# A change to a kernel

A Trainium2 kernel in raw Bass. Each change is traced through the code before it is run; then its result is given, and at the end why.

## The inputs

From the reference program:

~~~python
D_MODEL = 1024
BATCH = 1
SEQ = 512
DEPTH = 1
DEC_BATCH = 8
DEC_SEQ = 16
PAST_LEN = 128
CHUNK = 64
ROPE_THETA = 10000.0
NORM_EPS = 1e-6
NEG_INF = -1e30
Q_BLOCK = 128
MLA_HEADS = 8
MLA_NOPE = 64
MLA_ROPE = 32
MLA_V = 64
MLA_QK = MLA_NOPE + MLA_ROPE
Q_LORA = 384
KV_LORA = 256
MLA_SCALE = MLA_QK ** -0.5
SWA_HEADS = 8
SWA_KV_HEADS = 2
SWA_GROUP = SWA_HEADS // SWA_KV_HEADS
SWA_HEAD_DIM = 64
WINDOW = 128
WINDOW_CHUNKS = WINDOW // CHUNK
BAND = (WINDOW_CHUNKS + 1) * CHUNK
SWA_BUF = WINDOW
SWA_SCALE = SWA_HEAD_DIM ** -0.5
N_BRANCH = 2
BRANCH_WIDTH = MLA_HEADS * MLA_V
D_FF = -(-8 * D_MODEL // (3 * 256)) * 256
IN_SPLITS = (Q_LORA, KV_LORA, MLA_ROPE,
             SWA_HEADS * SWA_HEAD_DIM, SWA_KV_HEADS * SWA_HEAD_DIM, SWA_KV_HEADS * SWA_HEAD_DIM,
             N_BRANCH * D_MODEL)
IN_WIDTH = sum(IN_SPLITS)
kernel_name = "chunk_causal_mla_swa_gated_hybrid_step"
_drawn_inputs = setup_inputs
def setup_inputs(seed: int = 0) -> dict:
    key = jax.random.key(seed)
    ks = jax.random.split(key, 24)
    f32 = jnp.float32
    def nrm(k, shape, scale=1.0):
        return jax.random.normal(k, shape, f32) * scale
    def gain(k, dim):
        return 1.0 + 0.1 * jax.random.normal(k, (DEPTH, dim), f32)
    return {
        "x_prompt": nrm(ks[0], (BATCH, SEQ, D_MODEL)),
        "x_sample": nrm(ks[1], (DEC_BATCH, DEC_SEQ, D_MODEL)),
        "cache_mla_ckv": nrm(ks[2], (DEPTH, DEC_BATCH, PAST_LEN, KV_LORA)),
        "cache_mla_kpe": nrm(ks[3], (DEPTH, DEC_BATCH, PAST_LEN, MLA_ROPE)),
        "cache_swa_k": nrm(ks[4], (DEPTH, DEC_BATCH, SWA_BUF, SWA_KV_HEADS, SWA_HEAD_DIM)),
        "cache_swa_v": nrm(ks[5], (DEPTH, DEC_BATCH, SWA_BUF, SWA_KV_HEADS, SWA_HEAD_DIM)),
        "g_pre_mix": gain(ks[6], D_MODEL),
        "w_in": nrm(ks[7], (DEPTH, D_MODEL, IN_WIDTH), D_MODEL ** -0.5),
        "g_q": gain(ks[8], Q_LORA),
        "w_uq": nrm(ks[9], (DEPTH, Q_LORA, MLA_HEADS * MLA_QK), Q_LORA ** -0.5),
        "g_kv": gain(ks[10], KV_LORA),
        "w_ukv": nrm(ks[11], (DEPTH, KV_LORA, MLA_HEADS, MLA_NOPE + MLA_V), KV_LORA ** -0.5),
        "swa_sinks": nrm(ks[12], (DEPTH, SWA_HEADS)),
        "w_branch": nrm(ks[13], (DEPTH, N_BRANCH, BRANCH_WIDTH, D_MODEL), BRANCH_WIDTH ** -0.5),
        "w_out": nrm(ks[14], (DEPTH, D_MODEL, D_MODEL), D_MODEL ** -0.5),
        "g_post_mix": gain(ks[15], D_MODEL),
        "g_pre_ffn": gain(ks[16], D_MODEL),
        "w_gate_up": nrm(ks[17], (DEPTH, D_MODEL, 2 * D_FF), D_MODEL ** -0.5),
        "w_down": nrm(ks[18], (DEPTH, D_FF, D_MODEL), D_FF ** -0.5),
        "g_post_ffn": gain(ks[19], D_MODEL),
    }
def setup_inputs(seed=0):
    import zlib
    import numpy as np
    out = dict(_drawn_inputs(seed))
    spreads = {}
    factors = {'swa_sinks': 8.0}
    for name, (base, spread) in spreads.items():
        noise = np.random.default_rng([zlib.crc32(name.encode()), seed]).standard_normal(out[name].shape)
        drawn = base * np.exp(spread * noise) if base else spread * noise
        out[name] = __import__('jax').numpy.asarray(drawn.astype(out[name].dtype))
    for name, factor in factors.items():
        out[name] = (out[name] * factor).astype(out[name].dtype)
    return out
~~~

## The kernel

This version passes the check below. Parts that the changes do not touch are left out, as marked.

~~~python
from contextlib import ExitStack
import numpy as np
import concourse.bass as bass
from concourse import mybir
F32 = mybir.dt.float32
F32R = mybir.dt.float32r
BF16 = mybir.dt.bfloat16
ALU = mybir.AluOpType
ACT = mybir.ActivationFunctionType
AX_X = mybir.AxisListType.X
P = 128
D = 1024
SEQ = 512
STREAMS = 8
FRAMES = 16
PAST = 128
CHUNK = 64
TOK = SEQ + STREAMS * FRAMES
TILES = TOK // P
HALF = TOK // 2
KD = D // P
HEADS = 8
NOPE, ROPE, VDIM = 64, 32, 64
QK = NOPE + ROPE
QL, KVL = 384, 256
HD = 64
KV_HEADS = 2
MIX_COLS = 1440
IN_CHUNK = 480
DFF = 2816
KF = DFF // P
EPS = 1e-6
MLA_SCALE = QK ** -0.5
SWA_SCALE = HD ** -0.5
KEYS = PAST + FRAMES
C_KV, C_PE, C_QS, C_KS, C_VS = QL, QL + KVL, QL + KVL + ROPE, 1184, 1312
IN0, G0, G1, BR0, WO0, GU0, DN0 = 0, 12, 20, 28, 36, 44, 88
SLOTS = DN0 + KF
TURNS = [(kind, t) for t in range(TILES) for kind in ("qlat", "ckv", "qs")]
# ... lines 40 to 61 stand in the diff
    if kind == "ckv":
        return "dve"
    if kind == "qs":
        return "act"
    return "act" if n % 2 else "dve"
def job_counts():
    act = dve = 0
    out = []
    for kind, n in JOBS:
        who = job_engine(kind, n)
        act += who != "dve"
        dve += who != "act"
        out.append((act, dve))
    return out
JOB_COUNTS = job_counts()
NCH = SEQ // CHUNK
UNITS = []
for n in range(4):
    UNITS += [("mla_s", n, 0), ("mla_p", 3, n)]
for n in range(4):
    UNITS += [("mla_p", 2, n), ("swa_s", n, 0)]
for n in range(4):
    UNITS += [("mla_p", 1, n), ("mla_p", 0, n)]
NU = len(UNITS)
def group_key(unit):
    return unit[0], 0 if unit[0] == "swa_s" else unit[1]
KEYS_IN_ORDER = [group_key(u) for u in UNITS]
FIRST_OF = [KEYS_IN_ORDER.index(KEYS_IN_ORDER[n]) == n for n in range(NU)]
LAST_OF = [KEYS_IN_ORDER[n] not in KEYS_IN_ORDER[n + 1:] for n in range(NU)]
ENDED = [KEYS_IN_ORDER[n] for n in range(NU) if LAST_OF[n]]
GROUP = [ENDED.index(key) for key in KEYS_IN_ORDER]
NGROUPS = len(ENDED)
GROUP_KIND = {g: key[0] for g, key in enumerate(ENDED)}
# ... lines 95 to 175 left out
def rope_tables():
    half = HD // 2
    inv = np.float32(10000.0) ** (-np.arange(half, dtype=np.float32) / np.float32(half))
    pos = np.concatenate([np.arange(SEQ), PAST + np.arange(STREAMS * FRAMES) % FRAMES]).astype(np.float32)
# ... lines 180 to 183 left out
def build_layer(nc, x_prompt, x_sample, cache_mla_ckv, cache_mla_kpe, cache_swa_k, cache_swa_v,
# ... lines 185 to 249 left out
    h_part = {(half, part): area(f"h_part{half}{part}", [P, 4, HALF], 10240 + 1280 * (2 * half + part))
              for half in range(2) for part in range(2)}
# ... lines 252 to 269 left out
    qs_Ts = area("qs_Ts", [P, STREAMS, 4, FRAMES], 29728)
# ... lines 271 to 279 left out
    ckv_Ta = area("ckv_Ta", [P, 2, STREAMS, KEYS], 37536)
    kpe_Ta = area("kpe_Ta", [P, STREAMS, KEYS], 39840)
    k_Ta = area("k_Ta", [P, STREAMS, KEYS], 40992)
    c_kpe = area("c_kpe", [P, STREAMS, ROPE], 42144)
    c_v = area("c_v", [P, STREAMS, P], 42400)
    c_ckv = area("c_ckv", [P, STREAMS, KVL], 15360)
    ckv_new = area("ckv_new", [P, STREAMS, KVL], 17408)
    c_k = area("c_k", [P, STREAMS, P], 19456)
    q_T = area("q_T", [P, HEADS, SEQ], 0)
    q_Ts = area("q_Ts", [P, STREAMS, HEADS, FRAMES], 4096)
    k_T = area("k_T", [P, HEADS, SEQ], 5120)
    v_new = area("v_new", [P, STREAMS, P], 9216)
    v_p = area("v_p", [P, 4, SEQ], 20480)
    qabs = area("qabs", [P, 2, STREAMS, HEADS, FRAMES], 22528)
# ... lines 294 to 296 left out
    qs_Tz = area("qs_Tz", [P, STREAMS, 2, 4, FRAMES], 33440)
# ... lines 298 to 300 left out
    os_lo = area("os_lo", [P, 4, TOK], 12800, F32R)
# ... lines 302 to 354 left out
    with ExitStack() as ctx:
        ps = ctx.enter_context(nc.psum_tensor("ps", [P, 8, 512], F32))
# ... lines 357 to 386 left out
        ct_full, ct_rdy, cv_done, co_hi, co_lo = (sem(n) for n in ("ct_full", "ct_rdy", "cv_done", "co_hi", "co_lo"))
# ... lines 388 to 418 left out
        def job_emptied(eng, j):
            who = job_engine(*JOBS[j])
            act, dve = JOB_COUNTS[j]
            if who == "act":
                eng.wait_ge(job_act, act)
            else:
                eng.wait_ge(job_dve, dve)
        def job_scale(kind):
            return {"qs": SWA_SCALE, "q": MLA_SCALE}.get(kind, 1.0)
        def job_index(kind, n):
            return JOBS.index((kind, n))
        def rope_out(eng, base, x1v, x2v, cosv, sinv, ta, tb, tc, td, outs):
# ... lines 431 to 435 left out
            for part, x1o, x2o in outs:
                eng.tensor_tensor(x1o, part(ta), part(tb), ALU.subtract).then_inc(pool_step, 1)
                eng.tensor_tensor(x2o, part(tc), part(td), ALU.add).then_inc(pool_step, 1)
# ... lines 439 to 442 left out
        def job_copies(kind, n, bank):
# ... lines 444 to 447 left out
            if kind == "qs":
                if n == 4:
                    return [(qs_Ts[:], bank.rearrange("p (i b t) -> p b i t", i=4, b=STREAMS))]
                return [(qs_T[:, 2 * n:2 * n + 2], bank.rearrange("p (i c n) -> p c i n", i=4, c=2))]
            if kind == "uq":
                t, half = divmod(n, 2)
                return [(q_t[:, t, 4 * half:4 * half + 4, :], bank[:, 0:384].rearrange("p (h n) -> p h n", h=4))]
            if kind == "q":
                t, half = divmod(n, 2)
                h4 = slice(4 * half, 4 * half + 4)
                if t == 4:
                    return [(q_Ts[0:QK, :, h4, :], bank[0:QK, :].rearrange("p (h b t) -> p b h t", h=4, b=STREAMS))]
                return [(q_T[0:QK, h4, t * P:(t + 1) * P], bank[0:QK, :].rearrange("p (h n) -> p h n", h=4))]
            if kind == "cache":
                return [(ckv_Ta[:, :, n, 0:PAST], bank[:, 0:256].rearrange("p (k n) -> p k n", k=2)),
                        (k_Ta[:, n, 0:PAST], bank[:, 256:384]), (kpe_Ta[64:96, n, 0:PAST], bank[0:32, 384:512])]
            if kind == "wuk":
                return [(wuk_T[:, 2 * n:2 * n + 2, :], bank[0:64, :].rearrange("p (h n) -> p h n", h=2))]
            if kind == "qabs":
                ct, half = divmod(n, 2)
                return [(qabs[:, ct, :, 4 * half:4 * half + 4, :],
                         bank.rearrange("p (h b t) -> p b h t", h=4, b=STREAMS))]
            if kind == "kt":
# ... lines 471 to 477 left out
        def o_copies(k, hi):
            kind, a, _ = UNITS[k]
            bank = ps[:, out_bank(GROUP[k]), :]
            o_s = os_hi if hi else os_lo
# ... lines 482 to 491 left out
        def _(sp):
# ... lines 493 to 544 left out
            job_emptied(sp, job_index("uq", 8))
            job_emptied(sp, job_index("uq", 9))
# ... lines 547 to 615 left out
        def _(pool):
# ... lines 617 to 637 left out
            for b in range(STREAMS):
# ... lines 639 to 645 left out
            job_emptied(pool, job_index("uq", 8))
            job_emptied(pool, job_index("uq", 9))
# ... lines 648 to 679 left out
            pool.wait_ge(job_full, job_index("wuk", 3) + 1)
# ... lines 681 to 687 left out
        def _(act):
            def split_hi(r, arrived, to=None):
                act.wait_ge(w_raw[r], arrived)
                act.activation(whi[:, r % 2, :] if to is None else to, raw[:, r, :], ACT.Copy).then_inc(w_hi, 1)
# ... lines 692 to 709 left out
            for t in range(TILES):
                for half in range(2):
                    n = 2 * t + half
                    act.wait_ge(h_tr, n + 1)
                    act.activation(h_hi[:, 4 * half:4 * half + 4, t * P:(t + 1) * P],
                                   ps[:, 5 + n % 3, :].rearrange("p (k n) -> p k n", k=4), ACT.Copy).then_inc(h_hi_rdy, 1)
# ... lines 716 to 730 left out
            def part_sum_hi(i):
                act.wait_ge(hs_sum, i + 1)
                act.activation(hs_hi[:, i], hs_raw[:, i], ACT.Copy).then_inc(hs_hi_rdy, 1)
# ... lines 734 to 742 left out
            def gate_split_hi(m):
# ... lines 744 to 751 left out
                act.activation(gp_hi[kind][:], gate_source(kind, p), ACT.Copy).then_inc(gp_hi_rdy, 1)
            def gate_read(n):
# ... lines 754 to 757 left out
                if kind == "m1":
                    if p:
                        act.wait_ge(g_c11, p)
                    act.activation(g_u1[:], ps[:, bank, 0:HALF], ACT.Copy).then_inc(g_u1_rdy, 1)
                elif kind == "m6":
                    if p >= 2:
                        act.wait_ge(g_c12, p - 1)
                    act.activation(g_u2[p % 2][:], ps[:, bank, 0:HALF], ACT.Copy).then_inc(g_u2_rdy, 1)
                elif kind == "m7":
                    if p:
                        act.wait_ge(g_c22, p)
                    act.activation(g_u3[:], ps[:, bank, 0:HALF], ACT.Copy).then_inc(g_u3_rdy, 1)
                elif kind == "m4":
                    if p >= 2:
                        act.wait_ge(g_st[p % 2][0], 16 * (p // 2))
                    act.activation(g_out_s[p % 2][0][:, HALF:TOK], ps[:, bank, 0:HALF], ACT.Copy).then_inc(g_c21, 1)
# ... lines 774 to 809 left out
            def pt_copy(u):
# ... lines 811 to 820 left out
                act.activation(to, src, ACT.Copy).then_inc(pt_act, 1)
            def o_evac(u):
                act.wait_ge(pv_done, u + 1)
                for dst, src in o_copies(u, True):
                    ins = act.activation(dst, src, ACT.Copy)
                ins.then_inc(o_hi, 1)
            def job(j):
                kind, n = JOBS[j]
                bank = ps[:, job_bank(j), :]
                who = job_engine(kind, n)
                if who == "dve":
                    return
                act.wait_ge(job_full, j + 1)
                if kind == "qlat":
                    act.activation(ql_hi[:, :, n * P:(n + 1) * P], bank[:, 0:384].rearrange("p (k n) -> p k n", k=3),
                                   ACT.Copy).then_inc(job_act, 1)
                else:
                    copies = job_copies(kind, n, bank)
                    for dst, src in copies:
                        ins = act.activation(dst, src, ACT.Copy, scale=job_scale(kind))
                    ins.then_inc(job_act, 1)
            for j in range(JOBS1 + len(AHEAD)):
                job(j)
            def chunk_exps(c):
                n, _, e0, d0 = swa_keys(c)
                at0 = d0 if c % 2 == 0 else 1 + d0
                act.wait_ge(c_nm, c + 1)
                for b in range(4):
                    s = 4 * (c % 2) + b
                    p0 = SWA_PLACE * (b % 2) + e0
                    act.activation(probs_s[:, s, at0:at0 + n + 1], ps[:, 4 + b // 2, p0:p0 + n + 1], ACT.Exp,
                                   bias=nm_c[:, s:s + 1], accum_out=sum_c[:, s:s + 1]).then_inc(c_exp, 1)
            def chunk_pt(c):
                act.wait_ge(ct_full, c + 1)
                if c:
                    act.wait_ge(cv_done, c)
                i0 = swa_tiles(c)[0][0]
                for g in range(2):
                    act.activation(pt_s[:, 2 * g:2 * g + 2, i0:2, :],
                                   ps[:, 2 + g, :].rearrange("p (b i n) -> p b i n", b=2, i=2)[:, :, i0:2, :],
# ... lines 861 to 868 stand in the diff
                    job(j)
                if c:
                    chunk_out(c - 1)
# ... lines 872 to 883 stand in the diff
                    act.activation(om_hi[:, :, SEQ:TOK], ps[:, VALUE_BANK, :].rearrange("p (h n) -> p h n", h=4),
                                   ACT.Copy).then_inc(lv_hi, 1)
                if i >= 4 and LAST_OF[i - 4]:
                    o_evac(i - 4)
                if i < NU:
                    exps(i)
                if 2 <= i < NU + 2:
                    pt_copy(i - 2)
            with act.Fori(0, 2) as it:
                for j in range(4):
                    act.wait_ge(g_ld[j % 2], it * 32 + 16 * (j // 2 + 1))
                    act.activation(gate_r[:, j % 2], gate_r[:, j % 2], ACT.Sigmoid).then_inc(g_sig, 1)
                    after_slot(BR0, it, j)
                    act.wait_ge(b_sum, it * 4 + (j + 1))
                    act.activation(m_hi[:, bass.ds(it * 4 + j, 1), :].rearrange("p a n -> p (a n)"),
                                   mix_s[:, j % 2, :], ACT.Copy).then_inc(b_hi, 1)
            after_slot(WO0, 0, 0)
            after_slot(WO0, 0, 1)
            act.wait_ge(b_lo, 8)
            for j in range(4):
                split_hi(j, 16 * ((WO0 + 4 + j) // 4 + 1), wo_hi[:, j, :])
            def op_split_hi(m):
                kind, p = PRODUCTS[m]
                if kind in DIFFERENCES:
                    act.wait_ge(op_diff, difference_count(kind, p))
                else:
                    s = pair_slots(p)[kind == "m3"]
                    act.wait_ge(w_raw[s % 4], 16 * (s // 4 + 1))
                if p > 1:
                    act.wait_ge(op_used, product_count(kind, p - 1))
                act.activation(op_parts(kind, p)[0][:], op_source(kind, p), ACT.Copy).then_inc(op_hi_rdy, 1)
            def wo_square(half, t):
                if t < TILES - 1:
# ... lines 917 to 930 left out
            def h2_hi_copies(t):
                act.wait_ge(x1_st[t], 16)
                for half in range(2):
# ... lines 934 to 936 left out
                    act.activation(h2_hi[:, ks, t * P:(t + 1) * P], ps[:, 5 + n % 3, :].rearrange("p (k n) -> p k n", k=4),
                                   ACT.Copy).then_inc(h2_hi_rdy, 1)
                    act.activation(hT[:, 2 * t:2 * t + 2, ks, :], ps[:, 5 + n % 3, :].rearrange("p (k b n) -> p b k n", k=4, b=2),
                                   ACT.Copy).then_inc(h2_raw, 1)
# ... lines 941 to 955 left out
            def read_product(n):
# ... lines 957 to 960 left out
                if kind == "m1":
                    if p > 1:
                        act.wait_ge(c11_rdy, p - 1)
                    act.activation((u1 if p > 1 else u1_1)[:], ps[:, bank, 0:HALF], ACT.Copy).then_inc(u1_rdy, 1)
                elif kind == "m6":
                    if p > 1:
                        act.wait_ge(u_prod, 2 * p - 3)
                    act.activation(u2[p % 2][:], ps[:, bank, 0:HALF], ACT.Copy).then_inc(u2_rdy, 1)
                elif kind == "m7":
                    act.wait_ge(u_prod, 2 * p - 2)
                    act.activation(u3[:], ps[:, bank, 0:HALF], ACT.Copy).then_inc(u3_rdy, 1)
# ... lines 972 to 977 left out
            def sum_hi(i):
                act.wait_ge(sc_sum, i + 1)
                act.activation(sc_hi[:, i], sc_raw[:, i], ACT.Copy).then_inc(sc_hi_rdy, 1)
# ... lines 981 to 994 left out
            def gu_split_hi(u):
                act.wait_ge(u_prod, min(4 * u + 3, 2 * PAIRS - 1))
                act.activation(gu_hi[:, 2 * u:2 * u + 2, :], gu_f[:, 2 * u:2 * u + 2, :], ACT.Copy).then_inc(v_hi, 1)
# ... lines 998 to 1040 left out
        def _(pe):
# ... lines 1042 to 1106 left out
            for chunk in (1, 2):
                def z_bank_free(t):
                    if 5 * chunk + t >= 8:
                        pe.wait_ge(bank_empty, 5 * chunk + t - 7)
                for j in range(4):
                    tall(4 * chunk + j + 1, j % 2, IN_CHUNK, h_hi, h_lo, 2 * j, KD - 1, z_bank_free, z_mm, 5 * chunk)
# ... lines 1113 to 1120 left out
                if kind == "m1":
                    pe.wait_ge(g_c21, p - 1) if p >= 2 else pe.wait_ge(bank_empty, 10 + 5 * p)
                elif kind == "m2" and p >= 2:
                    pe.wait_ge(g_c11, p - 1)
                elif kind == "m5" and p >= 2:
                    pe.wait_ge(g_c12, p - 1)
                elif kind == "m6":
                    pe.wait_ge(g_u1_rdy, p + 1)
                elif kind == "m7":
                    pe.wait_ge(g_u2_rdy, p + 1)
                elif kind == "m4":
                    pe.wait_ge(g_u3_rdy, p + 1)
                elif kind == "m3":
                    pe.wait_ge(g_c22, p + 1)
                if p == 0 and i is not None:
                    pe.wait_ge(hs_lo_rdy, i + 1)
                for k in range(4):
                    w = slice(k * P, (k + 1) * P)
                    if left is None:
                        right = (hs_hi[:, i, k, :], hs_lo[:, i, k, :])
                    else:
                        cols = slice(left[1], left[1] + HALF)
                        right = (h_hi[:, left[0] + k, cols], h_lo[:, left[0] + k, cols])
                    ins = mm3(ps[:, bank, 0:HALF], (gp_hi[kind][:, w], gp_lo[kind][:, w]), right, first and k == 0, k == 3,
                              first)
                ins.then_inc(gp_used, 1)
            for n in range(NG):
                gate_product(n)
            def job(j):
                kind, n = JOBS[j]
                bank = ps[:, job_bank(j), :]
                if j in (2, 3):
                    pe.wait_ge(g_c21, GATE_PAIRS - 3 + j)
# ... lines 1154 to 1161 stand in the diff
                        ins = pe.transpose(bank[:, i * P:(i + 1) * P], z[:, n, i * P:(i + 1) * P], ident[:])
                elif kind == "ckv":
                    for i, c0 in enumerate((C_KV, C_KV + P, C_KS)):
                        pe.transpose(bank[:, i * P:(i + 1) * P], z[:, n, c0:c0 + P], ident[:])
                    ins = pe.transpose(bank[0:32, 384:512], z[:, n, C_PE:C_QS], ident[:])
                elif kind == "qs":
                    for i in range(4):
                        c0 = C_QS + i * P
                        ins = pe.transpose(bank[:, i * P:(i + 1) * P], z[:, n, c0:c0 + P], ident[:])
                elif kind == "uq":
                    t, half = divmod(n, 2)
                    job_emptied(pe, job_index("qlat", t))
                    if n == 0:
                        pe.wait_ge(wuq_rdy, 1)
                        pe.wait_ge(v_s_rdy, 1)
                        pe.wait_ge(z_st, 16 * 24)
                    rows = slice(t * P, (t + 1) * P)
                    cols = slice(384 * half, 384 * half + 384)
                    for k in range(3):
                        ins = mm3(bank[:, 0:384], (ql_hi[:, k, rows], ql_lo[:, k, rows]),
                                  (wuq_hi[:, k, cols], wuq_lo[:, k, cols]), k == 0, k == 2)
                elif kind == "q":
                    t, half = divmod(n, 2)
                    if n == 0:
                        pe.wait_ge(pool_step, Q_ROTATED)
                    for i in range(4):
                        ins = pe.transpose(bank[0:QK, i * P:(i + 1) * P], q_t[:, t, 4 * half + i, :], ident[:])
                elif kind == "cache":
                    pe.wait_ge(cache_in, 16 * 4)
                    pe.wait_ge(pool_step, Q_ROTATED)
                    for i in range(2):
                        pe.transpose(bank[:, i * P:(i + 1) * P], c_ckv[:, n, i * P:(i + 1) * P], ident[:])
                    pe.transpose(bank[:, 256:384], c_k[:, n, :], ident[:])
                    ins = pe.transpose(bank[0:32, 384:512], c_kpe[:, n, :], ident[:])
                elif kind == "wuk":
# ... lines 1197 to 1201 left out
                elif kind == "qabs":
                    ct, half = divmod(n, 2)
                    if n == 0:
                        for i in range(4):
                            job_emptied(pe, job_index("wuk", i))
                        job_emptied(pe, job_index("q", 8))
                        job_emptied(pe, job_index("q", 9))
# ... lines 1209 to 1212 left out
                elif kind == "kt":
# ... lines 1214 to 1223 left out
            def scores(u):
# ... lines 1225 to 1231 left out
                for c in range(2):
# ... lines 1233 to 1239 left out
                    elif kind == "mla_s":
                        for ct in range(2):
                            pe.matmul(out[:, 0:KEYS], qabs[:, ct, n, :, :], ckv_Ta[:, ct, n, :], start=(ct == 0), stop=False)
# ... lines 1243 to 1286 left out
                                                start=(i == 0), stop=(i == 1))
                else:
                    for i in range(a + 1):
                        for c in range(2):
                            h = 2 * b + c
                            ins = pe.matmul(bank[64 * c:64 * c + 64, b * P:(b + 1) * P], v_p[:, i, 64 * h:64 * h + 64],
                                            pt[:, c, i * P:(i + 1) * P], start=(i == 0), stop=(i == a))
                ins.then_inc(pv_done, 1)
            pe.wait_ge(z_rot, Z_ROTATED)
            pe.wait_ge(z_norm, 2 * TILES)
            for j in range(JOBS1 + len(AHEAD)):
                job(j)
            pe.wait_ge(v_s_rdy, 1)
            pe.wait_ge(probs_rdy, 6)
            def chunk_scores(c):
                n, k0, _, _ = swa_keys(c)
                if c:
                    pe.wait_ge(c_exp, 4 * c)
                for jp in range(2):
                    for g in range(2):
                        rows = slice(64 * g, 64 * g + 64)
                        p0 = SWA_PLACE * jp + k0
                        ins = pe.matmul(ps[:, 4 + g, p0:p0 + n], qs_T[rows, c, 2 * jp:2 * jp + 2, :],
                                        ks_T[rows, (c + 1) * CHUNK - n:(c + 1) * CHUNK], start=True, stop=True)
                ins.then_inc(c_full, 1)
            def chunk_turn(c):
                pe.wait_ge(c_norm, c + 1)
                if c:
                    pe.wait_ge(ct_rdy, 2 * c)
                for b in range(4):
                    for i, _ in swa_tiles(c):
                        ins = pe.transpose(ps[:, 2 + b // 2, 256 * (b % 2) + P * i:256 * (b % 2) + P * (i + 1)],
                                           probs_s[:, 4 * (c % 2) + b, 1 + P * i:1 + P * (i + 1)], ident[:])
                ins.then_inc(ct_full, 1)
            def chunk_values(c):
                pe.wait_ge(ct_rdy, 2 * c + 2)
                if c >= 2:
                    pe.wait_ge(co_lo, c - 1)
                tiles = swa_tiles(c)
# ... lines 1326 to 1332 stand in the diff
            for c in range(NCH):
                chunk_scores(c)
                for j in chunk_jobs(c, 0):
                    job(j)
                if c:
                    chunk_values(c - 1)
# ... lines 1339 to 1347 stand in the diff
                job_emptied(pe, j)
            pe.wait_ge(kpe_rdy, 1)
            pe.wait_ge(mask_in, 32)
            pe.wait_ge(tails_rdy, 4)
            pe.wait_ge(q_pad, 4)
            pe.wait_ge(new_in, 32)
            def latent_values():
                pe.wait_ge(o_hi, 4)
                pe.wait_ge(s_exp, 2 * NU)
                for h in range(0, HEADS, 2):
                    for ct in range(2):
                        for c in range(2):
                            ins = pe.matmul(ps[64 * c:64 * c + 64, VALUE_BANK, (h // 2) * P:(h // 2 + 1) * P],
                                            w_uv[:, ct, h + c, :], olat[:, ct, h + c, :], start=(ct == 0), stop=(ct == 1))
                ins.then_inc(lv_done, 1)
            def first_branch(k0, k1):
                wide(0, os_hi, os_lo, (2, 3), k0, k1, 4, 4)
            for i in range(NU):
                if i == 1:
                    job_emptied(pe, len(JOBS) - 2)
                    job_emptied(pe, len(JOBS) - 1)
                scores(i)
                if i >= 2:
                    turn(i - 2)
                if i >= 3:
                    outputs(i - 3)
            pe.wait_ge(w_lo, BRC + 1)
            pe.wait_ge(o_lo, lo_groups(ENDED.index(("swa_s", 0)) + 1))
            pe.wait_ge(s_exp, 2 * NU - 2)
            first_branch(0, 1)
            turn(NU - 2)
            outputs(NU - 3)
            latent_values()
# ... lines 1381 to 1385 left out
            for m in range(8):
                b = 4 * (m % 2)
                if m:
                    pe.wait_ge(w_lo, BRC + m + 1)
                    wide(m % 2, os_hi, os_lo, (b + 2, b + 3), 0, 4, 4, 4)
# ... lines 1391 to 1507 left out
        def _(dve):
# ... lines 1509 to 1540 left out
            def z_out(chunk):
                for t in range(TILES):
                    if t < TILES - 1:
                        dve.wait_ge(z_mm, 4 * chunk + t + 1)
                    else:
                        dve.wait_ge(w_used, 4 * (chunk + 1))
                    dve.tensor_copy(z[:, t, chunk * IN_CHUNK:(chunk + 1) * IN_CHUNK],
                                    ps[:, (5 * chunk + t) % 8, 0:IN_CHUNK]).then_inc(bank_empty, 1)
            z_out(0)
            def h_add(half, part):
                own = slice(4 * part, 4 * part + 4), slice(HALF * half, HALF * half + HALF)
                dve.tensor_tensor(h_part[half, part][:], h_hi[:, own[0], own[1]].bitcast(F32),
                                  h_lo[:, own[0], own[1]].bitcast(F32), ALU.add).then_inc(hs_part, 1)
# ... lines 1554 to 1599 left out
            def gate_read(n):
                kind, p = GATE_PRODUCTS[n]
                _, b_q, b_r = GATE_BANKS[p % 2]
                own = g_out_s[p % 2]
                if kind == "m2":
# ... lines 1605 to 1608 left out
                    dve.tensor_tensor(own[0][:, 0:HALF], ps[:, b_q, 0:HALF], g_u1[:], ALU.add).then_inc(g_c11, 1)
                elif kind == "m7":
# ... lines 1611 to 1614 left out
                    dve.tensor_tensor(own[1][:, HALF:TOK], ps[:, b_r, 0:HALF], g_u3[:], ALU.add).then_inc(g_c22, 1)
                elif kind == "m3":
                    dve.wait_ge(gp_used, n + 1)
                    dve.wait_ge(g_u2_rdy, p + 1)
                    dve.tensor_tensor(own[1][:, 0:HALF], ps[:, b_r, 0:HALF], g_u2[p % 2][:], ALU.add).then_inc(g_c12, 1)
            def rope_products(t):
                qk = z[:, t, C_QS:C_VS].rearrange("p (h d) -> p h d", d=HD)
                cos_b = cos_t[:, t, :].unsqueeze(1).to_broadcast([P, 10, 32])
                sin_b = sin_t[:, t, :].unsqueeze(1).to_broadcast([P, 10, 32])
                if t:
                    dve.wait_ge(z_rot, ROPE_STEPS * t)
                for to, x, factor in ((rope_a, qk[:, :, 0:32], cos_b), (rope_b, qk[:, :, 32:64], sin_b),
                                      (rope_c, qk[:, :, 32:64], cos_b), (rope_d, qk[:, :, 0:32], sin_b)):
                    dve.tensor_tensor(to[:], x, factor, ALU.mult).then_inc(z_rot, 1)
            def rope_sums(t):
                pairs = z[:, t, C_QS:C_KS].rearrange("p (i g d) -> p i g d", i=4, g=2)
                keys = z[:, t, C_KS:C_VS].rearrange("p (h d) -> p h d", d=HD)
                dve.wait_ge(z_rot, ROPE_STEPS * t + 4)
                for heads, to in ((slice(0, 4), pairs[:, :, 0, :]), (slice(4, 8), pairs[:, :, 1, :]), (slice(8, 10), keys)):
                    dve.tensor_tensor(to[:, :, 0:32], rope_a[:, heads], rope_b[:, heads], ALU.subtract).then_inc(z_rot, 1)
                    dve.tensor_tensor(to[:, :, 32:64], rope_c[:, heads], rope_d[:, heads], ALU.add).then_inc(z_rot, 1)
# ... lines 1636 to 1638 left out
            def key_rope_products():
                cos_k, sin_k = cos_t[:, :, 0:32:2], sin_t[:, :, 0:32:2]
                dve.wait_ge(z_rot, ROPE_STEPS * TILES)
                for to, x, factor in ((pe_part[0], pe_v[:, :, 0:16], cos_k), (pe_part[1], pe_v[:, :, 16:32], sin_k),
                                      (pe_part[2], pe_v[:, :, 16:32], cos_k), (pe_part[3], pe_v[:, :, 0:16], sin_k)):
                    dve.tensor_tensor(to, x, factor, ALU.mult).then_inc(z_rot, 1)
            def key_rope_sums():
                dve.wait_ge(z_rot, ROPE_STEPS * TILES + 4)
                dve.tensor_tensor(pe_v[:, :, 0:16], pe_part[0], pe_part[1], ALU.subtract).then_inc(z_rot, 1)
                dve.tensor_tensor(pe_v[:, :, 16:32], pe_part[2], pe_part[3], ALU.add).then_inc(z_rot, 1)
            def z_normalise(k):
                i, t = divmod(k, TILES)
                lo, width, g_b = ((0, QL, gq_b), (QL, KVL, gkv_b))[i]
                if t == 0:
                    dve.wait_ge(z_sd, i + 1)
                    dve.reciprocal(r_z[:, i, 0:TILES], sd_z[:, i, 0:TILES]).then_inc(z_rs, 1)
                    dve.wait_ge(z_rs, i + 1)
                dve.scalar_tensor_tensor(out=z[:, t, lo:lo + width], in0=z[:, t, lo:lo + width],
                                         scalar=r_z[:, i, t:t + 1], in1=g_b[:],
                                         op0=ALU.mult, op1=ALU.mult).then_inc(z_norm, 1)
            gate_difference("m5", 0)
            for m in range(3):
                gate_split_lo(m)
            z_out(2)
            dve.wait_ge(bank_empty, 15)
            dve.wait_ge(tab_in, 16 * 4)
            gate_difference("m6", 0)
            gate_split_lo(3)
            gate_difference("m7", 0)
            gate_split_lo(4)
            for n in range(NG):
                gate_read(n)
                if n + LEAD + 1 < NG and GATE_PRODUCTS[n + LEAD + 1][0] in DIFFERENCES:
# ... lines 1672 to 1687 stand in the diff
                dve.wait_ge(s_full, u + 1)
                dve.tensor_reduce(nm_c[:, col:col + 2], ps[:, b0:b0 + 2, 0:nk], AX_X, ALU.max, negate=True).then_inc(s_nm, 1)
            def normalise(u):
                nk = unit_keys(u)
                of_prompt, slot = probs_place(u)
                cols = slice(2 * (u % 4), 2 * (u % 4) + 2)
                to = (probs if of_prompt else probs_m)[:, 2 * slot:2 * slot + 2, 0:nk]
                dve.wait_ge(s_exp, 2 * u + 2)
                dve.reciprocal(inv_c[:, cols], sum_c[:, cols]).then_inc(s_inv, 1)
                dve.wait_ge(s_inv, u + 1)
                dve.tensor_tensor(to, to, inv_c[:, cols].unsqueeze(2).to_broadcast([P, 2, nk]), ALU.mult).then_inc(s_norm, 1)
            def pt_copy(u):
                w = unit_width(u)
                if turned_by(u) == "act":
                    return
                dve.wait_ge(pt_full, u + 1)
                if u >= 2:
                    dve.wait_ge(pv_done, u - 1)
                if turned_by(u) == "both":
                    to, src = (probs_T[:, u % 2, w:2 * w], ps[:, 5, 0:w])
                else:
                    to, src = (probs_T[:, u % 2, 0:2 * w], ps[:, turn_banks(u)[0], 0:2 * w])
                dve.tensor_copy(to, src).then_inc(pt_dve, 1)
            def o_evac(u):
                g = GROUP[u]
                if GROUP_KIND[g] == "mla_s":
                    return
                dve.wait_ge(o_hi, g + 1)
                for (dst, src), (hi_part, _) in zip(o_copies(u, False), o_copies(u, True)):
                    ins = dve.tensor_tensor(dst, src, hi_part.bitcast(F32), ALU.subtract)
                ins.then_inc(o_lo, 1)
            def job(j):
                kind, n = JOBS[j]
                bank = ps[:, job_bank(j), :]
                who = job_engine(kind, n)
                if who == "act":
                    return
                if kind == "qlat":
                    dve.wait_ge(job_act, JOB_COUNTS[j][0])
                    c = slice(n * P, (n + 1) * P)
                    dve.tensor_tensor(ql_lo[:, :, c], bank[:, 0:384].rearrange("p (k n) -> p k n", k=3),
                                      ql_hi[:, :, c].bitcast(F32), ALU.subtract).then_inc(job_dve, 1)
                    return
                dve.wait_ge(job_full, j + 1)
                for dst, src in job_copies(kind, n, bank):
                    if kind == "q":
                        ins = dve.tensor_scalar(dst, src, job_scale(kind), None, ALU.mult)
                    else:
                        ins = dve.tensor_copy(dst, src)
                ins.then_inc(job_dve, 1)
            for m in range(2):
                dve.wait_ge(g_st[0][m], 16 * (GATE_PAIRS // 2))
            for j in range(JOBS1):
                job(j)
            dve.wait_ge(job_full, JOBS1)
            dve.wait_ge(v_s_rdy, 1)
            dve.wait_ge(z_st, 16 * 24)
            dve.memset(probs_s[:, 0:4, 193:257], 0.0).then_inc(probs_rdy, 1)
            dve.memset(probs_s[:, 4:8, 1:65], 0.0).then_inc(probs_rdy, 1)
            dve.wait_ge(sink_in, 16)
            dve.wait_ge(job_act, JOB_COUNTS[JOBS1 - 1][0])
            dve.wait_ge(job_dve, JOB_COUNTS[JOBS1 - 1][1])
            for u in range(2):
                rows = slice(CHUNK * u, CHUNK * (u + 1))
                for at0 in SWA_SINK:
                    dve.tensor_copy(ps[rows, 4:6, at0:at0 + SWA_PLACE + 1:SWA_PLACE],
                                    sink_b[rows, u:HEADS:2].rearrange("p (g c) -> p g c", g=KV_HEADS)).then_inc(probs_rdy, 1)
            for j in range(JOBS1, JOBS1 + len(AHEAD)):
                job(j)
            for m in range(2):
                dve.wait_ge(g_st[1][m], 16 * (GATE_PAIRS // 2))
            def chunk_max(c):
                n, _, e0, _ = swa_keys(c)
                s = 4 * (c % 2)
                dve.wait_ge(c_full, c + 1)
                dve.tensor_reduce(nm_c[:, s:s + 4], ps[:, 4:6, :].rearrange("p g (j x) -> p g j x", j=2)[:, :, :, e0:e0 + n + 1],
                                  AX_X, ALU.max, negate=True).then_inc(c_nm, 1)
            def chunk_normalise(c):
                n, _, _, d0 = swa_keys(c)
                s = slice(4 * (c % 2), 4 * (c % 2) + 4)
                dve.wait_ge(c_exp, 4 * c + 4)
                dve.reciprocal(inv_c[:, s], sum_c[:, s]).then_inc(c_inv, 1)
                dve.wait_ge(c_inv, c + 1)
                dve.tensor_tensor(probs_s[:, s, 1 + d0:1 + d0 + n], probs_s[:, s, 1 + d0:1 + d0 + n],
                                  inv_c[:, s].unsqueeze(2).to_broadcast([P, 4, n]), ALU.mult).then_inc(c_norm, 1)
# ... lines 1773 to 1779 stand in the diff
                for j in chunk_jobs(c, 0):
                    job(j)
# ... lines 1782 to 1794 stand in the diff
                    dve.tensor_tensor(om_lo[:, :, SEQ:TOK], ps[:, VALUE_BANK, :].rearrange("p (h n) -> p h n", h=4),
                                      om_hi[:, :, SEQ:TOK].bitcast(F32), ALU.subtract).then_inc(lv_lo, 1)
                if i < NU:
                    row_max(i)
                if 1 <= i < NU + 1:
                    normalise(i - 1)
                if 2 <= i < NU + 2:
                    pt_copy(i - 2)
                if i >= 4 and LAST_OF[i - 4]:
                    o_evac(i - 4)
            with dve.Fori(0, 2) as it:
                for j in range(4):
                    m = it * 4 + j
                    dve.wait_ge(w_used, it * 4 + (BRC + j + 1))
                    dve.wait_ge(g_sig, it * 4 + (j + 1))
                    for b, to in enumerate((mix_a, mix_b)):
                        bank = 4 * (j % 2) + 2 * b
                        dve.tensor_tensor(to[:].rearrange("p (n c) -> p n c", n=2), ps[:, bank:bank + 2, 0:HALF],
                                          gate_r[:, j % 2, b, :].rearrange("p (n c) -> p n c", n=2),
                                          ALU.mult).then_inc(b_prod, 1)
                    dve.wait_ge(b_prod, it * 8 + 2 * (j + 1))
                    dve.tensor_tensor(mix_s[:, j % 2, :], mix_a[:], mix_b[:], ALU.add).then_inc(b_sum, 1)
                    after_slot(BR0, it, j)
                    dve.wait_ge(b_hi, it * 4 + (j + 1))
                    dve.tensor_tensor(m_lo[:, bass.ds(m, 1), :].rearrange("p a n -> p (a n)"), mix_s[:, j % 2, :],
                                      m_hi[:, bass.ds(m, 1), :].rearrange("p a n -> p (a n)").bitcast(F32),
                                      ALU.subtract).then_inc(b_lo, 1)
            after_slot(WO0, 0, 0)
            after_slot(WO0, 0, 1)
            for j in range(4):
                split_lo(WOC + 4 + j + 1, j, wo_hi, wo_lo, j)
            dve.wait_ge(wo_in, 16 * (TILES + 2))
            def op_split_lo(m):
# ... lines 1828 to 1890 left out
            def rows_at(half, part):
                return hT[:, 5 * half:5 * half + 5, 4 * part:4 * part + 4, :]
# ... lines 1893 to 1993 left out
_OUTS = [(1, SEQ, D), (STREAMS, FRAMES, D), (1, 1, SEQ, KVL), (1, 1, SEQ, ROPE), (1, 1, PAST, KV_HEADS, HD),
         (1, 1, PAST, KV_HEADS, HD), (1, STREAMS, FRAMES, KVL), (1, STREAMS, FRAMES, ROPE),
         (1, STREAMS, PAST, KV_HEADS, HD), (1, STREAMS, PAST, KV_HEADS, HD)]
# ... lines 1997 to 2010 left out
~~~

## The check

Each version is built for the chip and then run in the instruction-level simulator with its race detector on. The run must end, and the outputs must be finite and agree with the reference within bounds. A version can fail by a data race, a semaphore race, a deadlock, NaN or inf, wrong values, a read of memory that it has not written, or a refusal by the build. The simulator fills memory that was never written with NaN and refuses most reads of bytes that still belong to an earlier tile. The race detector takes semaphore waits and drains, with what follows from them, as order. Queue order serves between TensorE's matmuls and transposes, except in the row-tile case below; on another engine it does not order a compute instruction's write after an earlier compute instruction's read, whatever the distance. It also counts as data races, when nothing orders them, two engines on one PSUM bank and 32-partition quadrant, reads included; two matmuls from different row tiles of one tiling mode into one bank and quadrant; and two Pool instructions in which different Q7 cores both read or both write the same 16 partitions, the cores being counted from each operand's start partition. A wait on an engine's compute instruction covers its earlier compute instructions. Most reads of SBUF or PSUM bytes last written under another tensor's name are refused, padding included.

## Change 1, to the kernel above

~~~diff
--- before.py
+++ after.py
@@ -40,22 +40,23 @@
 JOBS1 = len(TURNS)
 AHEAD = [("uq", 0), ("uq", 1)]
 CHUNK_JOBS = [
-    ([("uq", 2)], [("uq", 3), ("uq", 4)], []),
-    ([("uq", 5)], [("uq", 6), ("uq", 7)], []),
-    ([("uq", 8)], [("uq", 9), ("kt", 0)], []),
-    ([("kt", 1)], [("kt", 2), ("kt", 3)], []),
-    ([("wuk", n) for n in range(4)], [("cache", b) for b in range(STREAMS)], []),
-    ([("q", n) for n in range(4)], [("q", n) for n in range(4, 10)], []),
-    ([("v", 0)], [("v", 1), ("qabs", 0)], []),
-    ([("qabs", 1), ("qabs", 2)], [("qabs", 3), ("v", 2)], [("v", 3)]),
+    ([("uq", 2)], [("uq", 3), ("uq", 4)]),
+    ([("uq", 5)], [("uq", 6), ("uq", 7)]),
+    ([("uq", 8)], [("uq", 9), ("kt", 0)]),
+    ([("kt", 1), ("wuk", 0), ("wuk", 1)], [("kt", 2), ("wuk", 2), ("wuk", 3)]),
+    ([("q", 0), ("q", 1), ("kt", 3)], [("q", n) for n in range(2, 7)]),
+    ([("q", n) for n in range(7, 10)] + [("cache", 0)], [("v", 0), ("cache", 1), ("cache", 2), ("cache", 3)]),
+    ([("cache", 4), ("v", 1)], [("cache", 5), ("qabs", 0), ("cache", 6), ("cache", 7)]),
+    ([("qabs", 1), ("qabs", 2)], [("v", 2), ("qabs", 3)]),
 ]
-JOBS = TURNS + AHEAD + [job for chunk in CHUNK_JOBS for part in chunk for job in part]
+BEHIND = [("v", 3)]
+JOBS = TURNS + AHEAD + [job for chunk in CHUNK_JOBS for part in chunk for job in part] + BEHIND
 def chunk_jobs(c, part):
     at0 = JOBS1 + len(AHEAD) + sum(len(jobs) for chunk in CHUNK_JOBS[:c] for jobs in chunk)
     at0 += sum(len(jobs) for jobs in CHUNK_JOBS[c][:part])
     return range(at0, at0 + len(CHUNK_JOBS[c][part]))
 def job_bank(j):
-    return 4 + (j + 1) % 4 if j < JOBS1 else (j - JOBS1) % 2
+    return 4 + (j + 1) % 4 if j < JOBS1 else (0, 1, 7)[(j - JOBS1) % 3]
 def job_engine(kind, n):
     if kind == "qlat":
         return "both"
@@ -861,8 +862,10 @@
                                    ACT.Copy).then_inc(ct_rdy, 1)
             def chunk_out(c):
                 act.wait_ge(cv_done, c + 1)
+                if c:
+                    act.wait_ge(co_lo, c)
                 act.activation(os_hi[:, :, c * CHUNK:(c + 1) * CHUNK],
-                               ps[:, 6 + c % 2, 0:256].rearrange("p (j n) -> p j n", j=4), ACT.Copy).then_inc(co_hi, 1)
+                               ps[:, 6, 256 * (c % 2):256 * (c % 2) + 256].rearrange("p (j n) -> p j n", j=4), ACT.Copy).then_inc(co_hi, 1)
             for c in range(NCH):
                 chunk_exps(c)
                 for j in chunk_jobs(c, 0):
@@ -872,12 +875,12 @@
                 for j in chunk_jobs(c, 1):
                     job(j)
                 chunk_pt(c)
-                for j in chunk_jobs(c, 2):
-                    job(j)
                 if c == 1:
                     split_hi(0, 16 * (BR0 // 4 + 1))
                     split_hi(1, 16 * (BR0 // 4 + 1))
             chunk_out(NCH - 1)
+            for j in range(len(JOBS) - len(BEHIND), len(JOBS)):
+                job(j)
             for i in range(NU + 4):
                 if i == NU + 2:
                     act.wait_ge(lv_done, 1)
@@ -1154,8 +1157,10 @@
                     pe.wait_ge(g_c12, GATE_PAIRS - 3 + j)
                 elif 4 <= j < JOBS1:
                     job_emptied(pe, j - 4)
-                elif j >= JOBS1 + 2:
-                    job_emptied(pe, j - 2)
+                elif j == JOBS1 + 2:
+                    job_emptied(pe, JOBS1 - 1)
+                elif j > JOBS1 + 2:
+                    job_emptied(pe, j - 3)
                 c = slice(n * P, (n + 1) * P)
                 if kind == "qlat":
                     for i in range(3):
@@ -1326,7 +1331,7 @@
                 for g in range(2):
                     for i, kt in tiles:
                         for u in range(2):
-                            ins = pe.matmul(ps[64 * u:64 * u + 64, 6 + c % 2, P * g:P * (g + 1)],
+                            ins = pe.matmul(ps[64 * u:64 * u + 64, 6, 256 * (c % 2) + P * g:256 * (c % 2) + P * (g + 1)],
                                             v_s[:, kt, 64 * g:64 * g + 64], pt_s[:, 2 * g:2 * g + 2, i, 64 * u:64 * u + 64],
                                             start=(i == tiles[0][0]), stop=(i == 1))
                 ins.then_inc(cv_done, 1)
@@ -1339,9 +1344,9 @@
                 for j in chunk_jobs(c, 1):
                     job(j)
                 chunk_turn(c)
-                for j in chunk_jobs(c, 2):
-                    job(j)
             chunk_values(NCH - 1)
+            for j in range(len(JOBS) - len(BEHIND), len(JOBS)):
+                job(j)
             pe.wait_ge(co_hi, NCH)
             pe.wait_ge(co_lo, NCH)
             for j in range(len(JOBS) - 6, len(JOBS) - 2):
@@ -1672,16 +1677,16 @@
                     gate_difference(*GATE_PRODUCTS[n + LEAD + 1])
                 if n + LEAD < NG:
                     gate_split_lo(n + LEAD)
-                if n < 5 * TILES and n % 5 == 2:
-                    rope_products(n // 5)
-                elif n < 5 * TILES and n % 5 == 4:
-                    rope_sums(n // 5)
-                if 13 <= n < 13 + 4 * TILES and n % 2:
-                    z_normalise((n - 13) // 2)
-                elif n == 34:
+                if n < 8 * TILES and n % 8 == 2:
+                    rope_products(n // 8)
+                elif n < 8 * TILES and n % 8 == 6:
+                    rope_sums(n // 8)
+                elif n == 8 * TILES + 2:
                     key_rope_products()
-                elif n == 36:
+                elif n == 8 * TILES + 4:
                     key_rope_sums()
+                if 12 <= n < 12 + 6 * TILES and n % 3 == 0:
+                    z_normalise((n - 12) // 3)
             def row_max(u):
                 nk, b0 = unit_keys(u), score_bank(u)
                 col = 2 * (u % 4)
@@ -1773,7 +1778,7 @@
             def chunk_out(c):
                 dve.wait_ge(co_hi, c + 1)
                 own = slice(c * CHUNK, (c + 1) * CHUNK)
-                dve.tensor_tensor(os_lo[:, :, own], ps[:, 6 + c % 2, 0:256].rearrange("p (j n) -> p j n", j=4),
+                dve.tensor_tensor(os_lo[:, :, own], ps[:, 6, 256 * (c % 2):256 * (c % 2) + 256].rearrange("p (j n) -> p j n", j=4),
                                   os_hi[:, :, own].bitcast(F32), ALU.subtract).then_inc(co_lo, 1)
             for c in range(NCH):
                 chunk_max(c)
@@ -1782,13 +1787,14 @@
                 chunk_normalise(c)
                 if c:
                     chunk_out(c - 1)
-                for part in (1, 2):
-                    for j in chunk_jobs(c, part):
-                        job(j)
+                for j in chunk_jobs(c, 1):
+                    job(j)
                 if c == 1:
                     split_lo(BRC + 1, 0)
                     split_lo(BRC + 2, 1)
             chunk_out(NCH - 1)
+            for j in range(len(JOBS) - len(BEHIND), len(JOBS)):
+                job(j)
             for i in range(NU + 4):
                 if i == NU + 2:
                     dve.wait_ge(lv_hi, 1)
~~~

### Trace

1. The diff, hunk by hunk.
 - `CHUNK_JOBS`: two parts per chunk instead of three, jobs reordered, `("v", 3)` moved to `BEHIND`; `JOBS`, `job_index`, `JOB_COUNTS` follow.
 - `job_bank`: later jobs rotate over banks 0, 1, 7 instead of 0, 1.
 - act `chunk_out`: new wait on `co_lo`; the value bank becomes 6, halves of 256 columns.
 - act loop: part 2 dropped, BEHIND job after the loop.
 - pe `job`: the bank-reuse wait becomes distance 3, with a special case at JOBS1+2.
 - pe `chunk_values`: writes bank 6 halves.
 - pe loop: part 2 dropped, BEHIND job after the last `chunk_values`.
 - dve gate loop: rope and normalise steps respaced.
 - dve `chunk_out`: reads bank 6 halves. dve loop: BEHIND job after the loop.

2. Job numbering. TURNS has 5*3 = 15, so JOBS1 = 15; AHEAD is 15 and 16. Chunk 0: 17 uq2, 18 uq3, 19 uq4. Chunk 1: 20 to 22 uq5 to uq7. Chunk 2: 23 uq8, 24 uq9, 25 kt0. Chunk 3: 26 kt1, 27 wuk0, 28 wuk1, 29 kt2, 30 wuk2, 31 wuk3. Chunk 4: 32 q0, 33 q1, 34 kt3, 35 to 39 q2 to q6. Chunk 5: 40 to 42 q7 to q9, 43 cache0, 44 v0, 45 to 47 cache1 to 3. Chunk 6: 48 cache4, 49 v1, 50 cache5, 51 qabs0, 52 cache6, 53 cache7. Chunk 7: 54 qabs1, 55 qabs2, 56 v2, 57 qabs3. BEHIND: 58 v3. The old list also had 59 entries: 17 + 3+3+3+3+12+10+3+5 = 59. The totals agree, so nothing is lost or doubled.

3. Banks. `(0, 1, 7)[(j - 15) % 3]`: 15→0, 16→1, 17→7, 18→0. Reuse distance is 3, and `job_emptied(pe, j - 3)` for j > 17 names the former user. For job 17, bank 7's earlier users are TURNS with 4 + (j+1)%4 = 7: j = 2, 6, 10, 14. The last is job 14, and `job_emptied(pe, JOBS1 - 1)` waits for it. Jobs 15 and 16 take banks 0 and 1 as before the change.

4. Does bank 7 have another user during the chunk loop? Scores use 4 and 5, turns use 2 and 3, values formerly used 6 and 7 and now only 6, so bank 7 is free. The sink copies write banks 4 and 5 only. Bank 6's previous user is the TURNS with (j+1)%4 = 2: j = 1, 5, 9, 13. Job 13 is ckv, emptied by dve. The PE's first `chunk_values(0)` is preceded by `pe.wait_ge(ct_rdy, 2)`, downstream of dve's `chunk_max(0)` and normalise. Those follow dve `dve.wait_ge(job_dve, JOB_COUNTS[JOBS1 - 1][1])`, and `c_norm` carries that order. This closes.

5. Bank 6 sharing between PE write, ACT read and DVE read. For c ≥ 2 `chunk_values` waits `co_lo, c - 1`, meaning chunk_out(c-2) on dve is done. At c = 1 there is no `co_lo` wait, only `ct_rdy >= 4`. Is PE's write to bank 6 columns 256..511 at c = 1 ordered after ACT's read of columns 0..255 (chunk_out(0))? ACT issues in loop trip 1: `chunk_exps(1)`, jobs, `chunk_out(0)`, jobs, `chunk_pt(1)`; the latter increments `ct_rdy` to 4. A wait on an engine's compute instruction covers its earlier compute instructions, so ACT's chunk_out(0) precedes `chunk_values(1)`. In general ACT's read for c-1 comes before `ct_rdy = 2c+2`.

6. DVE's read of c-1 against PE's write of c. DVE in trip c runs `chunk_max(c)`, jobs, `chunk_normalise(c)`, `chunk_out(c - 1)`, jobs. PE `chunk_values(c)` runs in trip c+1 after `chunk_scores(c+1)`, which waits `c_exp, 4*(c+1)`, and after part 0 jobs of c+1. Its own waits are `ct_rdy 2c+2` and `co_lo >= c-1`. `co_lo` is c only once dve chunk_out(c-1) is done. `ct_rdy(c)` follows `ct_full(c)`, which follows `c_norm(c+1)`, issued on dve before `chunk_out(c - 1)`. So nothing in these waits orders dve's read of the other half of bank 6 before PE's write; formerly they were different banks.

7. Can another wait close it? The new ACT wait `act.wait_ge(co_lo, c)` stands in act `chunk_out(c)`, which runs in trip c+1 after `cv_done >= c+1`, thus after the PE write; it protects ACT's read of c from DVE's read of c-1, but not PE. `chunk_values(c)` could be covered by job waits: PE part 0 jobs of trip c+1 and part 1 of trip c wait `job_emptied(pe, j - 3)`. A dve-emptied job at or after dve part 1 of trip c lies after `chunk_out(c - 1)` in dve order, so a PE wait on one would cover it.

8. Run that by engine, uq being even dve and odd act by `act if n % 2 else dve`, subject to the omitted opening of `job_engine`. c = 1: `chunk_values(1)` runs after job 23 (trip 2, part 0), whose wait is j-3 = 20 (uq5), plus qlat waits; job 23 is uq8 with `job_index("qlat", 4)`. Dve part 1 of trip 1 has jobs 21 (uq6) and 22 (uq7). PE waits through 20 only, and 20 sits in part 0. So job 23's wait covers nothing after dve's `chunk_out(0)`.

9. Other orderings at c = 1: `chunk_scores(2)` waits `c_exp >= 8`, which comes from `chunk_exps(1)` on ACT after `c_nm(2)`, dve's `chunk_max(1)`, before `chunk_out(0)`. `chunk_pt(1)` on ACT waits `ct_full >= 2` and `cv_done >= 1`; ACT's chunk_out(0) has no `co_lo` wait as c = 0. ACT's part 1 job 22 (uq7) waits `job_full`. PE's trip 1 jobs 21 and 22 wait on jobs 18 and 19. Job 19 (uq4) is dve part 1 of trip 0, before `chunk_out(0)`. None covers dve `chunk_out(0)`. At c = 1 the code has `if c >= 2`, so the PE does not wait on `co_lo` at all.

10. The geometry of that pair: PE writes `ps[64u.., 6, 256 + 128g ...]` on all 128 partitions; DVE reads `ps[:, 6, 0:256]`. They share bank 6 and every quadrant, on two engines, unordered. The Trainium skill's PSUM page says such a pair collides even at disjoint columns. ACT's `split_hi(0,..)` in trip 1 comes after `chunk_pt(1)` and gives no earlier order.

11. Accumulation in one bank: `start` clears bits across the whole bank on the quadrants it writes, but chunk c-1's group has finished before chunk c starts, and data bytes stay. Within a chunk the two `g` groups run one after another. No value fault follows.

12. Remaining hunks. Job dependencies: q0 (32) needs uq8 and uq9 rotated, and they come earlier; qabs0 (51) follows wuk3 and q9; pool's `job_index("wuk", 3)` follows the list. PE's tail `len(JOBS) - 6 .. - 2` names 53 to 56, then 57 and 58 at i == 1. For bank 7 that leaves job 56 ((41%3) = 2) emptied, and 53 is bank 7 too. Gate spacing: rope at n = 2..38, key rope 42 and 44, z_normalise every third n from 12 to 39, ten in all. NG is not printed.

13. Weighing: the bank 6 pair at c = 1 is met on the schedule graph itself, since the detector goes by waits. A deadlock from ACT's `co_lo` wait is not seen: dve `chunk_out(c-1)` needs only `co_hi >= c`, already issued. The forecast is a data race by PSUM bank conflict, between PE `chunk_values` and DVE `chunk_out`.

Verdict before the run: it fails with a data race (chance of passing: 7 in 100).

### Result

The version failed with a data race.

~~~text
PsumBankConflict: PSUM bank conflict (core 0): PE WRITE(ps) and the earlier DVE READ(ps) both use PSUM bank 6, partitions 0-31, and nothing orders them: the earlier instruction is DVE instruction #276 and engine PE is only synchronized with DVE instructions through #275.
Prior Instruction I-8917 : DVE TensorTensor wait:S[co_hi]>=1 out=[dt.float32r@os_lo_156_set:[[2560, 128], [640, 4], [1, 64]]] in=[dt.float32@ps_set+3072:[[4096, 128], [1, 256]], dt.float32@os_hi_155_set:[[2560, 128], [640, 4], [1, 64]]] op=AluOpType.subtract  update:S[co_lo]++1
Current Instruction I-3965 :  PE Matmult wait:S[ct_rdy]>=4 out=[dt.float32@ps_set+3328:[[4096, 64], [1, 128]]] in=[dt.float32@pt_s_154_set+128:[[1024, 128], [256, 2], [1, 64]], dt.float32@v_s_127_set:[[640, 128], [1, 64]]] start_tensor_calc=True stop_tensor_calc=True tile_size=(128, 64) tile_position=(0, 0) 
~~~

## Trying a fix

Steps 6, 9 and 10 found it: `co_hi` >= 1 marks DVE #276 as `chunk_out(0)`, and PE's `ct_rdy` >= 4 marks `chunk_values(1)`, both on bank 6. PE needs `co_lo` >= c from c = 1 on; the old distance of two suited alternating banks.

~~~diff
--- before.py
+++ after.py
@@ -1326,6 +1326,6 @@
             def chunk_values(c):
                 pe.wait_ge(ct_rdy, 2 * c + 2)
-                if c >= 2:
-                    pe.wait_ge(co_lo, c - 1)
+                if c:
+                    pe.wait_ge(co_lo, c)
                 tiles = swa_tiles(c)
                 for g in range(2):
~~~

`co_lo` reaches c when DVE `chunk_out(c - 1)` ends, so each write of bank 6 follows that read. No cycle: that read needs `co_hi` >= c, fed by `chunk_values(c - 1)`, one turn earlier on PE. In the tail, `qabs` 3 is now job 57, outside the four waits, but `co_hi` >= 8 and `co_lo` >= 8 follow its copy on either engine. What remains is the reordered jobs against left-out memory reuse. Chance of passing: 84 in 100.

The patched version passed the check.

The pass confirms the repair in the simulator (no chip run). It cures the fault: each PE write of bank 6 now follows DVE's read of the previous half. It gives up the overlap of that write with that read, which the shared bank forbids. ACT's `act.wait_ge(co_lo, c)` is left redundant, since `cv_done` >= c + 1 now implies it. The pass also bears out the forecast for `qabs` 3 and the reordered jobs.

## Why change 1 failed

The deciding rule is bank and quadrant, not address: it stands in the check's text and on the PSUM page of the Trainium skill. Before the change `6 + c % 2` put neighbouring chunks in different banks, so waiting for the DVE read two chunks back was enough.

The chip is exposed too: the page reports a TensorE write with a VectorE read colliding even at disjoint columns, with an error and mostly wrong data for the reader, when the two overlap.

The trace in hindsight. The forecast before the run was right. Steps 6 to 10 decided it: the missing `co_lo` wait at c = 1, and the same bank and quadrants despite disjoint columns.

Step 8 has two false phrases. The first is "Dve part 1 of trip 1 has jobs 21 (uq6) and 22 (uq7)". By `"act" if n % 2 else "dve"`, uq7 is ACT's, so DVE has only 21; step 9 itself gives 22 to ACT. The conclusion holds, since PE's wait reaches only job 20.

The second is "subject to the omitted opening of `job_engine`": that opening is printed at the end of the diff's first hunk and the rest in the kernel, so the engine assignment needs no such caveat.

Step 12 left NG open. The patched version keeps the job order, bank rotation and gate spacing, and its pass settles that doubt for the simulator. No second fault showed.

To carry over. When buffers that alternated between two PSUM banks are folded into halves of one bank, recheck each wait that was set for a reuse distance of two. Where the halves share a 32-partition quadrant, the write must now be ordered after the other engine's read of the previous half, by that wait or by another.
